# A change to a kernel

A Trainium2 kernel in raw Bass. Each change is traced through the code before it is run; then its result is given, and at the end why.

## The inputs

From the reference program:

~~~python
D_MODEL = 1024
BATCH = 1
SEQ = 512
DEPTH = 1
DEC_BATCH = 1
DEC_SEQ = 256
PAST_LEN = 128
HEAD_DIM = 64
A_Q_HEADS = 8
A_KV_HEADS = 2
A_GROUP = A_Q_HEADS // A_KV_HEADS
B_WINDOWS = (128, 512, 2048)
B_DILATIONS = (1, 4, 16)
B_N_GROUPS = len(B_WINDOWS)
B_HEADS_PER_GROUP = 4
B_HEADS = B_N_GROUPS * B_HEADS_PER_GROUP
D_FF = 4 * D_MODEL
GRID_W = 64
AXIAL_THETA = 10000.0
PARTIAL_THETA = 500000.0
PARTIAL_ROPE_DIM = HEAD_DIM // 4
Q_BLOCK = 128
EPS = 1e-6
A_Q_W = A_Q_HEADS * HEAD_DIM
A_KV_W = A_KV_HEADS * HEAD_DIM
B_W = B_HEADS * HEAD_DIM
B_OUT_W = B_HEADS_PER_GROUP * HEAD_DIM
IN_SPLITS = (A_Q_W, A_KV_W, A_KV_W, B_W, B_W, B_W, D_MODEL, D_MODEL)
IN_W = sum(IN_SPLITS)
kernel_name = "hybrid_axial_gqa_dilated_encoder"
_drawn_inputs = setup_inputs
def setup_inputs(seed: int = 0) -> dict:
    key = jax.random.key(seed)
    ks = jax.random.split(key, 13)
    f32 = jnp.float32
    def w(k, shape, fan_in):
        return jax.random.normal(k, shape, f32) * (fan_in ** -0.5)
    def gain(k, shape):
        return 1.0 + 0.02 * jax.random.normal(k, shape, f32)
    return {
        "x_prompt": jax.random.normal(ks[0], (BATCH, SEQ, D_MODEL), f32),
        "x_sample": jax.random.normal(ks[1], (DEC_BATCH, DEC_SEQ, D_MODEL), f32),
        "w_in": w(ks[2], (DEPTH, D_MODEL, IN_W), D_MODEL),
        "w_a_out": w(ks[3], (DEPTH, A_Q_W, D_MODEL), A_Q_W),
        "w_b_out": w(ks[4], (DEPTH, B_OUT_W, D_MODEL), B_OUT_W),
        "w_out": w(ks[5], (DEPTH, D_MODEL, D_MODEL), D_MODEL),
        "g_mix": gain(ks[6], (DEPTH, D_MODEL)),
        "q_gain": gain(ks[7], (DEPTH, HEAD_DIM)),
        "k_gain": gain(ks[8], (DEPTH, HEAD_DIM)),
        "g_mlp": gain(ks[9], (DEPTH, D_MODEL)),
        "w_up": w(ks[10], (DEPTH, D_MODEL, D_FF), D_MODEL),
        "w_down": w(ks[11], (DEPTH, D_FF, D_MODEL), D_FF),
        "g_final": gain(ks[12], (D_MODEL,)),
    }
def setup_inputs(seed=0):
    import zlib
    import numpy as np
    out = dict(_drawn_inputs(seed))
    spreads = {}
    factors = {'g_mix': 8.0, 'q_gain': 8.0, 'k_gain': 8.0, 'g_mlp': 9.121, 'g_final': 8.251}
    for name, (base, spread) in spreads.items():
        noise = np.random.default_rng([zlib.crc32(name.encode()), seed]).standard_normal(out[name].shape)
        drawn = base * np.exp(spread * noise) if base else spread * noise
        out[name] = __import__('jax').numpy.asarray(drawn.astype(out[name].dtype))
    for name, factor in factors.items():
        out[name] = (out[name] * factor).astype(out[name].dtype)
    return out
~~~

## The kernel

This version passes the check below. Parts that the changes do not touch are left out, as marked.

~~~python
from contextlib import ExitStack
import numpy as np
import concourse.bass as bass
from concourse import mybir
F32 = mybir.dt.float32
F32R = mybir.dt.float32r
ALU = mybir.AluOpType
ACT = mybir.ActivationFunctionType
AX_X = mybir.AxisListType.X
P = 128
D = 1024
KC = D // P
TILES, PROMPT_TILES = 6, 4
TOK = TILES * P
PROMPT, SAMPLE = 512, 256
HALF = TOK // 2
HD = 64
A_HEADS, A_KV, A_GROUP = 8, 2, 4
B_HEADS, B_GROUPS = 4, 3
FF = 4096
COLS = 512
EPS = 1e-6
SCALE = HD ** -0.5
RING = 16
MLP_STEPS = FF // COLS
NEG = -1.0e30
Q_A, K_A, V_A, Q_B, K_B, V_B, G_A, G_B = 0, 512, 640, 768, 1536, 2304, 3072, 4096
GW = B_HEADS * HD
STAT_A = TILES * A_HEADS
STAT_B = TILES * B_HEADS
STATS = STAT_A + B_GROUPS * STAT_B
def weight_blocks():
    def full(name, matrix, col, rows):
        return (name, [[(matrix, k * P, col, COLS)] for k in range(rows // P)])
    def paired(name, cols):
        return (name, [[("w_in", k * P, c, COLS // len(cols)) for c in cols] for k in range(KC)])
# ... lines 37 to 47 left out
    branch_a, band, classes = [], [], []
# ... lines 49 to 60 left out
def make_schedule():
# ... lines 62 to 64 left out
    branch_a, band, classes = attention_units()
    steps, units, finished, turned, fresh = [], [], set(), set(), []
    state = {"cut": 0, "tick": 0}
    def cuts(limit):
        for _ in range(limit):
            n = state["cut"]
            if n < len(owner) and (n < RING or owner[n - RING] in finished):
                steps.append(("hi", n))
                state["cut"] += 1
    def unit(name, i, count, rate=0):
        need = len(owner) - owner[::-1].index(name)
        cuts(max(0, need - state["cut"]))
        assert state["cut"] >= need
        for j in range(rate - 1):
            steps.append(("part", name, i, sizes[name] * j // rate, sizes[name] * (j + 1) // rate))
            attend(1)
        steps.append(("unit", name, i))
        if i == count - 1:
            finished.add(name)
        cuts(2)
    def next_unit():
        if branch_a:
            last_keys = branch_a[0][2][0][1] + branch_a[0][2][0][2] - 1
            return branch_a.pop(0) if ("kva", last_keys) in turned else None
        if classes and ("qk" + classes[0][0], classes[0][1]) in turned:
            return classes.pop(0)
        if band and ("qk0", TILES - 1) in turned:
            return band.pop(0)
        return None
    def attend(count):
        for _ in range(count):
            if branch_a or band or classes:
                new = next_unit()
                if new is None:
                    return
                units.append(new)
            i = state["tick"]
            early = i < len(units) and units[i][0] != "A" and units[i - 2][0] != "A"
            if early:
                steps.append(("scores", i))
            if 0 <= i - 2 < len(units):
                steps.append(("turn_p", i - 2))
            if i < len(units) and not early:
                steps.append(("scores", i))
            if 0 <= i - 3 < len(units):
                steps.append(("pv", i - 3))
            state["tick"] += 1
    waiting = []
    def turn_next():
        b, t = waiting.pop(0)
        steps.append(("turn_qk", b, t))
        fresh.append((b, t))
    def rotated_unit(name, t, rate=0):
        unit(name, t, TILES, rate)
        waiting.append((name, t))
        while len(waiting) > 2:
            turn_next()
    steps.append(("norm", 0))
# ... lines 123 to 127 left out
    steps += [("turn", 1, 0), ("turn", 1, 1), ("part", "qa", 1, 0, 2)]
    for k in range(2, KC - 1):
        cuts(1)
        steps += [("part", "qa", t, k, k + 1) for t in range(2)]
        if k in (3, 5):
            steps.append(("norm", (k + 1) // 2))
    steps += [("turn", 2, 0), ("turn", 2, 1)]
    rotated_unit("qa", 0)
    for t in range(3, TILES):
        if t + 1 < TILES:
            steps.append(("norm", t + 1))
        steps += [("turn", t, 0), ("turn", t, 1)]
        rotated_unit("qa", t - 2)
    rotated_unit("qa", TILES - 2)
    rotated_unit("qa", TILES - 1)
    for name, rate in (("kva", 3), ("qk0", 3), ("v12", 3), ("qk1", 3), ("qk2", 3)):
        for t in range(TILES):
            if name == "v12":
                unit(name, t, TILES, rate)
                if waiting:
                    turn_next()
            else:
                rotated_unit(name, t, rate)
            attend(1)
            turned.update(fresh)
            fresh.clear()
    while waiting:
        turn_next()
        attend(1)
        turned.update(fresh)
        fresh.clear()
    while band:
        attend(1)
    left = iter(range(TILES))
    def attend_or_turn():
        if state["tick"] < len(units) + 3:
            attend(1)
            if state["tick"] == len(units) + 3:
                steps.append(("send_stats",))
        else:
            t = next(left, None)
            if t is not None:
                steps.append(("turn_a", t))
    for i in range(8):
        unit("ga0", i, 8, 2 if state["tick"] < len(units) + 3 else 0)
        attend_or_turn()
        if i in (5, 6):
            attend_or_turn()
    assert not list(left)
    for i in range(8):
        unit("ya0", i, 8)
        if i == 0:
            steps.append(("fetch_stats",))
        if i == 2:
            steps.append(("combine",))
        if i == 6:
            steps.append(("fetch_shares",))
    turns = [("turn_b", s, c) for s in range(2) for c in range(2)]
    for i in range(8):
        unit("gb0", i, 8)
        if i == 0:
            steps.append(("weight",))
        if i in (3, 4, 5, 6):
            steps.append(turns.pop(0))
    for name in ("yb0", "gb1", "yb1", "ga1"):
        for i in range(8):
            unit(name, i, 8)
    after = {0: [0], 1: [1], 2: [2, 4], 3: [3], 4: [5], 5: [6], 7: [7]}
    for i in range(8):
        unit("ya1", i, 8)
        steps += [("split_mix", c) for c in after.get(i, [])]
    steps.append(("load_x",))
    for i in range(TILES):
        unit("wo0", i, TILES)
    for i in range(TILES):
        unit("wo1", i, TILES)
        steps.append(("norm2", i))
# ... lines 205 to 211 left out
class Plan:
    def __init__(self):
        self.blocks, self.units, self.steps = make_schedule()
# ... lines 215 to 233 left out
        for n, c in enumerate(self.chunks):
            self.landed_total[n % RING] += 16 * len(c)
            self.landed.append(self.landed_total[n % RING])
def stat_col(branch, t, h):
    return t * A_HEADS + h if branch == "A" else STAT_A + int(branch) * STAT_B + t * B_HEADS + h
def build(nc, x_prompt, x_sample, w_in, w_a_out, w_b_out, w_out, g_mix, q_gain, k_gain, g_mlp, w_up,
          w_down, g_final, rope_a_tab, rope_b_tab, mask_tab, ident_tab, y_prompt, y_sample):
    plan = Plan()
    blocks, units, steps = plan.blocks, plan.units, plan.steps
    matrices = {"w_in": w_in[0], "w_a_out": w_a_out[0], "w_b_out": w_b_out[0], "w_out": w_out[0]}
    w_up, w_down = w_up[0], w_down[0]
    def x_rows(t):
        return x_prompt[0, t * P:(t + 1) * P, :] if t < PROMPT_TILES \
            else x_sample[0, (t - PROMPT_TILES) * P:(t - PROMPT_TILES + 1) * P, :]
    def y_rows(t):
        return y_prompt[0, t * P:(t + 1) * P, :] if t < PROMPT_TILES \
            else y_sample[0, (t - PROMPT_TILES) * P:(t - PROMPT_TILES + 1) * P, :]
    with ExitStack() as ctx:
        def sb(stack, name, shape, dt=F32):
            return stack.enter_context(nc.sbuf_tensor(name, shape, dt))
        def sem(name):
            return ctx.enter_context(nc.semaphore(name))
# ... lines 256 to 270 left out
        neg_max = sb(ctx, "neg_max", [P, STATS])
        den = sb(ctx, "den", [P, STATS])
        eps = sb(ctx, "eps", [P, 1])
        ssq = sb(ctx, "ssq", [P, 2])
        rms = sb(ctx, "rms", [P, 2])
        qk_ssq = sb(ctx, "qk_ssq", [P, 8])
        qk_rms = sb(ctx, "qk_rms", [P, 8])
        st = ExitStack()
        x_in = sb(st, "x_in", [P, TILES, D])
        gain_bc = sb(st, "gain_bc", [P, D])
        xn = sb(st, "xn", [P, 2, D])
        st.close()
        st = ExitStack()
# ... lines 284 to 290 left out
        rot = sb(st, "rot", [P, 512])
# ... lines 292 to 309 left out
        gate = sb(st, "gate", [P, 4, TOK])
# ... lines 311 to 337 left out
        stats_dram = nc.dram_tensor("stats_scratch", [TOK, 16], F32, kind="Internal").ap()
        weights_dram = nc.dram_tensor("weights_scratch", [TOK, 8], F32, kind="Internal").ap()
        def banks(name):
            return [ctx.enter_context(nc.psum_tensor(f"{name}{i}", [P, 512], F32)) for i in range(2)]
# ... lines 342 to 356 left out
        turned = sem("turned")
        turn_hi = sem("turn_hi")
        turn_free = [sem(f"turn_free{i}") for i in range(2)]
        qk_squares = sem("qk_squares")
        qk_roots = sem("qk_roots")
# ... lines 362 to 364 left out
        maxed = sem("maxed")
# ... lines 366 to 387 left out
        dve_step = sem("dve_step")
        N_UNITS, N_TURNS, N_CHUNKS, N_BLOCKS = len(plan.unit_no), len(plan.turn_no), len(plan.chunks), len(blocks)
        assert N_UNITS % 2 == 0 and len(units) % 2 == 0
        FIRST_SLOT = N_CHUNKS % RING
        assert RING == 2 * KC
        def free_of(sems, n):
            return sems[n % 2], n // 2 + 1
        def wait_bank(eng, sems, n):
            if n >= 2:
                eng.wait_ge(sems[n % 2], n // 2)
        def tokens_of(name, t):
            if name in ("v12", "qk1", "qk2"):
                return slice(t, PROMPT, 4) if t < PROMPT_TILES else slice(PROMPT + t - 4, TOK, 2)
            return slice(t * P, (t + 1) * P)
        def block_end(b):
            name = blocks[b][0]
            return plan.unit_no[("unit", name, 7 if name[0] in "gy" else TILES - 1)] + 1
# ... lines 405 to 407 left out
        def _(sp):
            def load_chunks(ns):
                for n in ns:
                    if n >= RING:
                        sp.wait_ge(unit_done, block_end(plan.owner[n - RING]))
                    at = 0
                    for matrix, row, col, width in plan.chunks[n]:
                        sp.dma_start(ring_whole[:, n % RING, at:at + width],
                                     matrices[matrix][row:row + P, col:col + width]).then_inc(landed[n % RING], 16)
                        at += width
            def load_x(t):
                sp.dma_start(x_in[:, t, :], x_rows(t)).then_inc(x_landed[t], 16)
            load_x(0)
            sp.dma_start(gain_bc[:, :], g_mix[0].partition_broadcast(P)).then_inc(gain_in, 16)
            sp.dma_start(ident[:, :], ident_tab).then_inc(ident_in, 16)
            load_chunks((0, 1))
            load_x(1)
            load_chunks(range(2, KC))
            load_x(2)
            sp.dma_start(rope_raw[:, :, :, :], rope_a_tab).then_inc(rope_in, 16)
            sp.dma_start(qk_gain[:, 0, :], q_gain[0].partition_broadcast(P)).then_inc(rope_in, 16)
            sp.dma_start(qk_gain[:, 1, :], k_gain[0].partition_broadcast(P)).then_inc(rope_in, 16)
            for t in range(3, TILES):
                load_x(t)
            load_chunks(range(KC, 2 * KC))
            sp.dma_start(band_mask[:, :], mask_tab[:, 0:3 * P]).then_inc(tables_in, 16)
            sp.dma_start(class_mask[:, :, :],
                         mask_tab[:, 3 * P:].rearrange("p (m c) -> p m c", m=3)).then_inc(tables_in, 16)
            sp.dma_start(rope_b[:, :, :, :], rope_b_tab).then_inc(tables_in, 16)
            load_chunks(range(2 * KC, N_CHUNKS))
            sp.wait_ge(unit_done, block_end(plan.index["wo0"]))
            with sp.Fori(0, MLP_STEPS) as i:
                for c in range(2 * KC):
                    if c == 0:
                        sp.wait_ge(scored, i * 8 + len(units))
                    if c == KC:
                        sp.wait_ge(unit_done, i * (2 * TILES) + N_UNITS)
                    src = w_up[c * P:(c + 1) * P, bass.ds(i * COLS, COLS)] if c < KC else \
                        w_down[bass.ds(i * COLS + (c % 4) * P, P), (c - KC) // 4 * COLS:((c - KC) // 4 + 1) * COLS]
                    slot = (N_CHUNKS + c) % RING
                    sp.dma_start(ring_whole[:, slot, :], src).then_inc(landed[slot], 16)
            for t in range(TILES):
                sp.wait_ge(y_ready, t + 1)
                sp.dma_start(y_rows(t), x2[:, t, :]).then_inc(y_out, 16)
            sp.wait_ge(y_out, 16 * TILES)
        @block.gpsimd
        def _(pool):
            def cut_lo(slot):
                pool.tensor_tensor(ring_lo[:, slot, :], ring_whole[:, slot, :], ring_hi[:, slot, :].bitcast(F32),
                                   ALU.subtract).then_inc(lo_cut, 1)
            for s in steps:
                if s[0] == "hi":
                    n = s[1]
                    pool.wait_ge(hi_cut, n + 1)
                    cut_lo(n % RING)
                elif s[0] == "split_mix" and s[1] < 4:
                    c = s[1]
                    pool.wait_ge(mix_hi, mix_order.index(c) + 1)
                    pool.tensor_tensor(act_lo[:, c, :], mixed_0[:, c, :], act_hi[:, c, :].bitcast(F32),
                                       ALU.subtract).then_inc(mix_ready_0, 1)
            with pool.Fori(0, MLP_STEPS) as i:
                for c in range(2 * KC):
                    n = N_CHUNKS + c
                    pool.wait_ge(hi_cut, i * (2 * KC) + n + 1)
                    cut_lo(n % RING)
        @block.tensor
        def _(pe):
            def split_product(out, sta, mov, first, last):
                pe.matmul(out, sta[0], mov[0], start=first, stop=False)
                pe.matmul(out, sta[0], mov[1], start=False, stop=False)
                return pe.matmul(out, sta[1], mov[0], start=False, stop=last)
            def ring(slot, cols=slice(0, COLS)):
                return ring_hi[:, slot, cols], ring_lo[:, slot, cols]
            begun = {}
            def unit(name, i, end):
                n = plan.unit_no[("unit", name, i)]
                begin = begun.get(n, 0)
                begun[n] = end
                if begin == 0:
                    wait_bank(pe, unit_free, n)
                out = unit_ps[n % 2]
                first_chunk, size = plan.start[name], plan.size[name]
                token_major = name[:2] not in ("ga", "gb", "ya", "yb")
                if name == "qa" and begin == 0:
                    pe.wait_ge(*free_of(turn_free, plan.turn_no[("turn", i, 1)]))
                if name == "ya0" and i == 0:
                    for t in (TILES - 2, TILES - 1):
                        pe.wait_ge(*free_of(turn_free, plan.turn_no[("turn_a", t)]))
                if name == "yb0" and i == 0:
                    for c in range(2):
                        pe.wait_ge(*free_of(turn_free, plan.turn_no[("turn_b", 1, c)]))
                for k in range(begin, end):
                    if i == 0:
                        pe.wait_ge(lo_cut, first_chunk + k + 1)
                    if name == "wo0" and i == 0:
                        pe.wait_ge(*((mix_ready_0, k + 1) if k < 4 else (mix_ready_1, k - 3)))
                    slot = (first_chunk + k) % RING
                    if token_major:
                        cols = tokens_of(name, i)
                        last = split_product(out[:, :], (act_hi[:, k, cols], act_lo[:, k, cols]), ring(slot),
                                             k == 0, k == size - 1)
                    else:
                        c, h = i // 2, i % 2
                        hi, lo = {"g": (act_hi, act_lo), "a": (oTa_hi, oTa_lo),
                                  "b": (oTb_hi, oTb_lo)}[name[0] if name[0] == "g" else name[1]]
                        cols = slice(h * HALF, (h + 1) * HALF)
                        last = split_product(out[:, 0:HALF], ring(slot, slice(c * P, (c + 1) * P)),
                                             (hi[:, k, cols], lo[:, k, cols]), k == 0, k == size - 1)
                return last
# ... lines 517 to 547 left out
            def turn_p(u):
                n = plan.turn_no[("turn_p", u)]
                width = sum(seg[2] for seg in units[u][2])
                pe.wait_ge(expd, u + 1)
                wait_bank(pe, turn_free, n)
                for b in range(width):
                    last = pe.transpose(turn_ps[n % 2][:, b * P:(b + 1) * P],
                                        probs[:, u % 2, b * P:(b + 1) * P], ident[:, :])
                last.then_inc(turned, 1)
# ... lines 557 to 653 left out
        def _(act):
            act.wait_ge(dve_step, 1)
            class_at = [u for u, (branch, _, _) in enumerate(units) if branch in "12"]
            class_units = [units[u][:2] for u in class_at]
            band_end = max(u for u, unit in enumerate(units) if unit[0] == "0") + 1
            act.activation(rms[:, 0:1], eps[:, :], ACT.Sqrt)
            def cut_hi(slot):
                act.activation(ring_hi[:, slot, :], ring_whole[:, slot, :], ACT.Copy).then_inc(hi_cut, 1)
            def cut_mlp(i, c):
                slot = (N_CHUNKS + c) % RING
                act.wait_ge(landed[slot], i * 16 + (plan.landed_total[slot] + 16))
                cut_hi(slot)
            def norm(x_ap, junk, n):
                act.activation(junk, x_ap, ACT.Square, accum_out=ssq[:, n % 2:n % 2 + 1]).then_inc(squares, 1)
                act.wait_ge(squares, n + 1)
                act.activation(rms[:, n % 2:n % 2 + 1], ssq[:, n % 2:n % 2 + 1], ACT.Sqrt, scale=1.0 / D,
                               bias=eps[:, :]).then_inc(roots, 1)
            def take_unit(name, i):
                n = plan.unit_no[("unit", name, i)]
                bank = unit_ps[n % 2]
                if name in ("qa", "kva", "qk0", "qk1", "qk2"):
                    q = plan.qk_no[("turn_qk", name, i)]
                    act.wait_ge(unit_done, n + 1)
                    if q >= 2:
                        before = next(x for x, m in plan.qk_no.items() if m == q - 2)
                        act.wait_ge(turned, plan.turn_no[before] + 1)
                    if name == "qa":
                        act.activation(tok[:, q % 2, :].rearrange("p (g k d) -> p g k d", g=A_GROUP, k=A_KV),
                                       bank[:, :].rearrange("p (k g d) -> p g k d", k=A_KV, g=A_GROUP),
                                       ACT.Copy).then_inc(unit_free[n % 2], 1)
                    elif name == "kva":
                        act.activation(v_a[:, i, :], bank[:, P:2 * P], ACT.Copy)
                        act.activation(v_b[:, i, 0:GW], bank[:, 2 * P:], ACT.Copy)
                        act.activation(tok[:, q % 2, 0:P], bank[:, 0:P], ACT.Copy).then_inc(unit_free[n % 2], 1)
                    else:
                        act.activation(tok[:, q % 2, :], bank[:, :], ACT.Copy).then_inc(unit_free[n % 2], 1)
                    if name in ("qa", "kva"):
                        nh = A_HEADS if name == "qa" else A_KV
                        act.wait_ge(qk_squares, q + 1)
                        act.activation(qk_rms[:, 0:nh], qk_ssq[:, 0:nh], ACT.Sqrt, scale=1.0 / HD,
                                       bias=eps[:, :]).then_inc(qk_roots, 1)
                elif name == "v12":
                    act.wait_ge(unit_done, n + 1)
                    act.activation(v_b[:, i, GW:], bank[:, :], ACT.Copy).then_inc(unit_free[n % 2], 1)
                elif name[0] == "g":
                    order = ["ga0", "gb0", "gb1", "ga1"].index(name)
                    if order == 0:
                        act.wait_ge(scored, band_end)
                    else:
                        act.wait_ge(*free_of(unit_free, plan.unit_no[("unit", ["ya0", "yb0", "yb1"][order - 1], i)]))
                    act.wait_ge(unit_done, n + 1)
                    act.activation(gate[:, i // 2, i % 2 * HALF:(i % 2 + 1) * HALF], bank[:, 0:HALF], ACT.Exp,
                                   scale=-1.0).then_inc(unit_free[n % 2], 1)
            for s in steps:
                kind = s[0]
# ... lines 709 to 712 left out
                elif kind == "norm":
                    t = s[1]
                    act.wait_ge(x_landed[t], 16)
                    if t >= 2:
                        act.wait_ge(turned, plan.turn_no[("turn", t - 2, 1)] + 1)
                    norm(x_in[:, t, :], xn[:, t % 2, :], t)
                elif kind == "norm2":
                    t = s[1]
                    act.wait_ge(*free_of(unit_free, plan.unit_no[("unit", "wo1", t)]))
                    if t >= 2:
                        act.wait_ge(turned, plan.turn_no[("turn2", t - 2, 1)] + 1)
                    norm(x2[:, t, :], xn2[:, t % 2, :], TILES + t)
                elif kind in ("turn", "turn2"):
                    n, t, half = plan.turn_no[s], s[1], s[2]
                    act.wait_ge(turned, n + 1)
                    act.activation(act_hi[:, 4 * half:4 * half + 4, t * P:(t + 1) * P],
                                   turn_ps[n % 2][:, :].rearrange("p (c t) -> p c t", c=4),
                                   ACT.Copy).then_inc(turn_hi, 1)
                elif kind == "turn_qk":
                    n, name, t = plan.turn_no[s], s[1], s[2]
                    act.wait_ge(turned, n + 1)
                    if name in ("qk1", "qk2"):
                        order = class_units.index((name[2], t))
# ... lines 736 to 753 left out
                elif kind == "scores":
                    u = s[1]
                    branch, t, segs = units[u]
                    act.wait_ge(maxed, u + 1)
                    if branch == "A" and u >= 2:
                        act.wait_ge(turned, plan.turn_no[("turn_p", u - 2)] + 1)
                    src = score_ps[u % 2] if branch == "A" else probs[:, u % 2, :]
                    at = 0
                    for j, (h, k0, nk) in enumerate(segs):
                        col = stat_col(branch, t, h)
                        last = act.activation(probs[:, u % 2, at:at + nk * P], src[:, at:at + nk * P], ACT.Exp,
                                              bias=neg_max[:, col:col + 1], scale=SCALE if branch == "A" else 1.0,
                                              accum_out=den[:, col:col + 1])
                        at += nk * P
                    last.then_inc(expd, 1)
                elif kind == "turn_p":
                    u, n = s[1], plan.turn_no[s]
                    width = P * sum(seg[2] for seg in units[u][2])
                    act.wait_ge(turned, n + 1)
                    if u >= 2:
                        act.wait_ge(out_done, u - 1)
                    act.activation(probsT[:, u % 2, 0:width], turn_ps[n % 2][:, 0:width],
                                   ACT.Copy).then_inc(turn_free[n % 2], 1)
                elif kind == "turn_a":
                    n, t = plan.turn_no[s], s[1]
                    act.wait_ge(turned, n + 1)
                    act.activation(oTa_hi[:, :, t * P:(t + 1) * P],
                                   turn_ps[n % 2][:, :].rearrange("p (c t) -> p c t", c=4),
                                   ACT.Copy).then_inc(turn_hi, 1)
                elif kind == "turn_b":
                    n, seq, c = plan.turn_no[s], s[1], s[2]
                    first, width = (0, PROMPT) if seq == 0 else (PROMPT, SAMPLE)
                    act.wait_ge(turned, n + 1)
                    act.activation(oTb_hi[:, c, first:first + width], turn_ps[n % 2][:, 0:width],
                                   ACT.Copy).then_inc(turn_hi, 1)
# ... lines 789 to 808 left out
                elif kind == "split_mix":
                    c = s[1]
                    act.wait_ge(mixed_done, 2 * c + 2 if c >= 4 else 8)
                    act.wait_ge(unit_done, block_end(plan.index["ga1"]))
                    act.activation(act_hi[:, c, :], mixed[c // 4][:, c % 4, :], ACT.Copy).then_inc(mix_hi, 1)
                elif kind == "hi_up":
# ... lines 815 to 821 left out
            def relus(i):
                for v in range(8):
                    act.wait_ge(scored, i * 8 + (len(units) + v + 1))
                    act.activation(relu[:, v % 2, :], score_ps[v % 2][:, 0:HALF], ACT.Relu).then_inc(relu_done, 1)
                    cut_mlp(i, KC + v)
# ... lines 827 to 834 left out
                if t >= 2:
                    act.wait_ge(y_ready, t - 1)
                norm(x2[:, t, :], xn2[:, t % 2, :], n)
        @block.vector
        def _(dve):
            chain = [0]
            def link(ins):
                chain[0] += 1
                ins.then_inc(dve_step, 1)
                dve.wait_ge(dve_step, chain[0])
            link(dve.memset(eps[:, :], EPS))
            def normed(n, dst, src, gain):
                dve.wait_ge(roots, n + 1)
                link(dve.reciprocal(rms[:, n % 2:n % 2 + 1], rms[:, n % 2:n % 2 + 1]))
                return dve.scalar_tensor_tensor(dst, src, rms[:, n % 2:n % 2 + 1], gain, ALU.mult, ALU.mult)
            def lo_of_turn(n, hi, lo, src):
                return dve.tensor_tensor(lo, src, hi.bitcast(F32), ALU.subtract)
            def rotate_a(name, t):
# ... lines 853 to 856 left out
                buf = tok[:, q % 2, 0:width]
                pos = t % PROMPT_TILES
                cos, sin = (rope_qc, rope_qs) if name == "qa" else (rope_kc, rope_ks)
                dve.wait_ge(*free_of(unit_free, n))
                if q:
                    dve.wait_ge(tok_ready, q)
                link(dve.tensor_tensor(rot[:, 0:width], buf, buf, ALU.mult))
                dve.tensor_reduce(qk_ssq[:, 0:nh], rot[:, 0:width].rearrange("p (h d) -> p h d", d=HD), AX_X,
                                  ALU.add).then_inc(qk_squares, 1)
                dve.wait_ge(qk_roots, q + 1)
                link(dve.reciprocal(qk_rms[:, 0:nh], qk_rms[:, 0:nh]))
                heads = buf.rearrange("p (h d) -> p h d", d=HD)
                link(dve.tensor_tensor(heads, heads, qk_rms[:, 0:nh].unsqueeze(2).broadcast_to([P, nh, HD]), ALU.mult))
                pairs = buf.rearrange("p (h a x e) -> p h a x e", h=nh, a=2, x=2)
                turned_pairs = rot[:, 0:width].rearrange("p (h a x e) -> p h a x e", h=nh, a=2, x=2)
                sines = sin[:, pos, :].rearrange("p (a x e) -> p a x e", a=2, x=2)
                for x in range(2):
                    last = dve.tensor_tensor(turned_pairs[:, :, :, x, :], pairs[:, :, :, 1 - x, :],
                                             sines[:, :, x, :].unsqueeze(1).broadcast_to([P, nh, 2, 16]), ALU.mult)
                link(last)
                link(dve.tensor_tensor(heads, heads, cos[:, pos, :].unsqueeze(1).broadcast_to([P, nh, HD]), ALU.mult))
                dve.tensor_tensor(buf, buf, rot[:, 0:width], ALU.add).then_inc(tok_ready, 1)
            def rotate_b(name, t):
                q = plan.qk_no[("turn_qk", name, t)]
                n = plan.unit_no[("unit", name, t)]
                row = t % PROMPT_TILES if name == "qk0" else 4 + t
                front = tok[:, q % 2, :].rearrange("p (h d) -> p h d", d=HD)[:, :, 0:16]
                other = rot[:, 0:P].rearrange("p (h d) -> p h d", d=16)
                cos = rope_b[:, row, 0, :].unsqueeze(1).broadcast_to([P, 8, 16])
                dve.wait_ge(*free_of(unit_free, n))
                dve.wait_ge(tok_ready, q)
                for x in range(2):
                    last = dve.tensor_tensor(other[:, :, 8 * x:8 * x + 8], front[:, :, 8 - 8 * x:16 - 8 * x],
                                             rope_b[:, row, 1, 8 * x:8 * x + 8].unsqueeze(1)
                                             .broadcast_to([P, 8, 8]), ALU.mult)
                link(last)
                link(dve.tensor_tensor(front, front, cos, ALU.mult))
                dve.tensor_tensor(front, front, other, ALU.add).then_inc(tok_ready, 1)
            def maxima(u):
                branch, t, segs = units[u]
                dve.wait_ge(scored, u + 1)
                ns, width = len(segs), segs[0][2] * P
                col = stat_col(branch, t, segs[0][0])
                cols = neg_max[:, col:col + ns]
                bank = score_ps[u % 2][:, 0:ns * width]
                if branch == "A":
                    link(dve.tensor_reduce(cols, bank.rearrange("p (s w) -> p s w", s=ns), AX_X, ALU.max))
                    dve.tensor_scalar(cols, cols, -SCALE, None, ALU.mult).then_inc(maxed, 1)
                    return
                if u >= 2:
                    dve.wait_ge(turned, plan.turn_no[("turn_p", u - 2)] + 1)
                dst = probs[:, u % 2, 0:ns * width]
                if branch == "0":
                    first = (segs[0][1] - t + 1) * P
# ... lines 911 to 924 left out
                link(dve.tensor_reduce(cols, dst.rearrange("p (s w) -> p s w", s=ns), AX_X, ALU.max))
                dve.tensor_scalar(cols, cols, -1.0, None, ALU.mult).then_inc(maxed, 1)
            def take_out(u):
                branch, t, segs = units[u]
# ... lines 929 to 932 left out
                if branch == "A":
                    link(dve.reciprocal(den[:, col:col + ns], den[:, col:col + ns]))
                    dve.tensor_tensor(o_a[:, t, h * HD:(h + ns) * HD].rearrange("p (s d) -> p s d", d=HD),
                                      src[:, :, h // A_GROUP, :],
                                      den[:, col:col + ns].unsqueeze(2).broadcast_to([P, ns, HD]),
                                      ALU.mult).then_inc(out_read, 1)
                else:
                    dst = o_b[:, int(branch), t, h * HD:(h + ns) * HD].rearrange("p (s d) -> p s d", d=HD)
# ... lines 941 to 943 left out
            for s in steps:
# ... lines 945 to 961 left out
                elif kind == "unit":
# ... lines 963 to 987 left out
                    elif name[0] == "g":
                        part = gate[:, i // 2, i % 2 * HALF:(i % 2 + 1) * HALF]
                        dve.wait_ge(*free_of(unit_free, n))
                        link(dve.tensor_scalar(part, part, 1.0, None, ALU.add))
                        dve.reciprocal(part, part).then_inc(dve_step, 1)
                        chain[0] += 1
                    elif name[0] == "y":
                        c, h = i // 2, i % 2
                        cols = slice(h * HALF, (h + 1) * HALF)
                        into = mixed[int(name[2])][:, c, cols]
                        if i == 0:
                            dve.wait_ge(dve_step, chain[0])
                        dve.wait_ge(unit_done, n + 1)
                        if name in ("ya0", "yb1"):
                            dve.tensor_tensor(into, unit_ps[n % 2][:, 0:HALF], gate[:, c, cols],
                                              ALU.mult).then_inc(unit_free[n % 2], 1)
                        else:
                            part = mix_part[:, i % 2, :]
                            dve.tensor_tensor(part, unit_ps[n % 2][:, 0:HALF], gate[:, c, cols],
                                              ALU.mult).then_inc(unit_free[n % 2], 1)
                            dve.wait_ge(*free_of(unit_free, n))
                            dve.tensor_tensor(into, into, part, ALU.add).then_inc(mixed_done, 1)
# ... lines 1010 to 1020 left out
                elif kind == "send_stats":
                    dve.wait_ge(expd, len(units))
                    for j, (src, g) in enumerate(((neg_max, 1), (neg_max, 2), (den, 1), (den, 2))):
                        first = STAT_A + g * STAT_B
# ... lines 1025 to 1033 left out
                elif kind == "turn_b":
# ... lines 1035 to 1037 left out
                    at = (slice(None), c, slice(first, first + width))
                    lo_of_turn(n, oTb_hi[at], oTb_lo[at], turn_ps[n % 2][:, 0:width]).then_inc(turn_free[n % 2], 1)
                elif kind == "combine":
                    dve.wait_ge(stats_back, 16)
# ... lines 1042 to 1070 left out
            def square_up(i):
                for v in range(8):
                    h, c = v // 4, v % 4
                    cols = slice(h * HALF, (h + 1) * HALF)
                    dve.wait_ge(relu_done, i * 8 + v + 1)
                    dve.scalar_tensor_tensor(usq[:, v % 2, :], score_ps[v % 2][:, 0:HALF], 0.0, relu[:, v % 2, :],
                                             ALU.max, ALU.mult).then_inc(u_squared[v % 2], 1)
                    dve.wait_ge(u_squared[v % 2], i * 4 + v // 2 + 1)
                    dve.tensor_copy(u_hi[:, c, cols], usq[:, v % 2, :]).then_inc(dve_step, 1)
                    dve.wait_ge(dve_step, i * 8 + (chain[0] + v + 1))
                    dve.tensor_tensor(u_lo[:, c, cols], usq[:, v % 2, :], u_hi[:, c, cols].bitcast(F32),
                                      ALU.subtract).then_inc(u_ready, 1)
            def add_down(i, w):
                t, j = w // 2, w % 2
                dve.wait_ge(unit_done, i * (2 * TILES) + (N_UNITS + w + 1))
                part = x2[:, t, j * COLS:(j + 1) * COLS]
                dve.tensor_tensor(part, part, unit_ps[w % 2][:, :], ALU.add).then_inc(unit_free[w % 2], 1)
# ... lines 1088 to 1093 left out
            def output(t):
                normed(2 * TILES + t, x2[:, t, :], x2[:, t, :], gain_fin[:, :]).then_inc(y_ready, 1)
# ... lines 1096 to 1100 left out
def rope_angles(pos, dim, theta):
    freqs = np.float32(theta) ** (-(np.arange(dim // 2, dtype=np.float32) * np.float32(2.0)) / np.float32(dim))
    return pos.astype(np.float32)[:, None] * freqs[None, :].astype(np.float32)
def shape_tables():
    pos = np.arange(PROMPT)
    row, col = rope_angles(pos // 64, HD // 2, 10000.0), rope_angles(pos % 64, HD // 2, 10000.0)
# ... lines 1107 to 1123 left out
_INS = ["x_prompt", "x_sample", "w_in", "w_a_out", "w_b_out", "w_out", "g_mix", "q_gain", "k_gain", "g_mlp",
        "w_up", "w_down", "g_final"]
_TABLES = ["rope_a_tab", "rope_b_tab", "mask_tab", "ident_tab"]
def kernel(**inputs):
# ... lines 1128 to 1132 left out
    for name in _INS + _TABLES:
        a = np.ascontiguousarray(inputs[name] if name in inputs else tables[name])
        arrays[f"in_{name}"] = a
        args.append(nc.dram_tensor(f"in_{name}", a.shape, mybir.dt.from_np(a.dtype), kind="ExternalInput").ap())
    for name, n in (("y_prompt", PROMPT), ("y_sample", SAMPLE)):
        args.append(nc.dram_tensor(name, (1, n, D), F32, kind="ExternalOutput").ap())
# ... lines 1139 to 1142 left out
~~~

## The check

Each version is built for the chip and then run in the instruction-level simulator with its race detector on. The run must end, and the outputs must be finite and agree with the reference within bounds. A version can fail by a data race, a semaphore race, a deadlock, NaN or inf, wrong values, a read of memory that it has not written, or a refusal by the build. The simulator fills memory that was never written with NaN and refuses most reads of bytes that still belong to an earlier tile. The race detector takes semaphore waits and drains, with what follows from them, as order. Queue order serves between TensorE's matmuls and transposes, except in the row-tile case below; on another engine it does not order a compute instruction's write after an earlier compute instruction's read, whatever the distance. It also counts as data races, when nothing orders them, two engines on one PSUM bank and 32-partition quadrant, reads included; two matmuls from different row tiles of one tiling mode into one bank and quadrant; and two Pool instructions in which different Q7 cores both read or both write the same 16 partitions, the cores being counted from each operand's start partition. A wait on an engine's compute instruction covers its earlier compute instructions. Most reads of SBUF or PSUM bytes last written under another tensor's name are refused, padding included.

## Change 1, to the kernel above

~~~diff
--- before.py
+++ after.py
@@ -131,14 +131,14 @@
         steps += [("part", "qa", t, k, k + 1) for t in range(2)]
         if k in (3, 5):
             steps.append(("norm", (k + 1) // 2))
-    steps += [("turn", 2, 0), ("turn", 2, 1)]
+    steps += [("turn", 2, 0), ("turn", 2, 1), ("norm", 4), ("turn", 3, 0), ("turn", 3, 1)]
     rotated_unit("qa", 0)
-    for t in range(3, TILES):
-        if t + 1 < TILES:
-            steps.append(("norm", t + 1))
+    rotated_unit("qa", 1)
+    steps.append(("norm", 5))
+    rotated_unit("qa", 2)
+    for t in range(4, TILES):
         steps += [("turn", t, 0), ("turn", t, 1)]
-        rotated_unit("qa", t - 2)
-    rotated_unit("qa", TILES - 2)
+        rotated_unit("qa", t - 1)
     rotated_unit("qa", TILES - 1)
     for name, rate in (("kva", 3), ("qk0", 3), ("v12", 3), ("qk1", 3), ("qk2", 3)):
         for t in range(TILES):
@@ -151,16 +151,11 @@
             attend(1)
             turned.update(fresh)
             fresh.clear()
-    while waiting:
-        turn_next()
-        attend(1)
-        turned.update(fresh)
-        fresh.clear()
     while band:
         attend(1)
     left = iter(range(TILES))
     def attend_or_turn():
-        if state["tick"] < len(units) + 3:
+        if classes or state["tick"] < len(units) + 3:
             attend(1)
             if state["tick"] == len(units) + 3:
                 steps.append(("send_stats",))
@@ -169,7 +164,11 @@
             if t is not None:
                 steps.append(("turn_a", t))
     for i in range(8):
-        unit("ga0", i, 8, 2 if state["tick"] < len(units) + 3 else 0)
+        if waiting:
+            turn_next()
+        unit("ga0", i, 8, 2 if classes or state["tick"] < len(units) + 3 else 0)
+        turned.update(fresh)
+        fresh.clear()
         attend_or_turn()
         if i in (5, 6):
             attend_or_turn()
@@ -182,20 +181,19 @@
             steps.append(("combine",))
         if i == 6:
             steps.append(("fetch_shares",))
-    turns = [("turn_b", s, c) for s in range(2) for c in range(2)]
-    for i in range(8):
-        unit("gb0", i, 8)
-        if i == 0:
-            steps.append(("weight",))
-        if i in (3, 4, 5, 6):
-            steps.append(turns.pop(0))
-    for name in ("yb0", "gb1", "yb1", "ga1"):
-        for i in range(8):
-            unit(name, i, 8)
-    after = {0: [0], 1: [1], 2: [2, 4], 3: [3], 4: [5], 5: [6], 7: [7]}
-    for i in range(8):
-        unit("ya1", i, 8)
-        steps += [("split_mix", c) for c in after.get(i, [])]
+    def gated(gate, out, lag, behind_gate, behind_out):
+        for i in range(8 + lag):
+            if i < 8:
+                unit(gate, i, 8)
+                steps.extend(behind_gate.get(i, []))
+            if i >= lag:
+                unit(out, i - lag, 8)
+                steps.extend(behind_out.get(i - lag, []))
+    gated("gb0", "yb0", 6, {0: [("weight",)], 2: [("turn_b", 0, 0)], 3: [("turn_b", 1, 0)], 4: [("turn_b", 0, 1)],
+                            5: [("turn_b", 1, 1)]}, {})
+    gated("gb1", "yb1", 3, {}, {})
+    after = {4: [0], 5: [1, 4], 6: [2, 5, 3], 7: [6, 7]}
+    gated("ga1", "ya1", 3, {}, {i: [("split_mix", c) for c in cs] for i, cs in after.items()})
     steps.append(("load_x",))
     for i in range(TILES):
         unit("wo0", i, TILES)
@@ -274,7 +272,10 @@
         ssq = sb(ctx, "ssq", [P, 2])
         rms = sb(ctx, "rms", [P, 2])
         qk_ssq = sb(ctx, "qk_ssq", [P, 8])
-        qk_rms = sb(ctx, "qk_rms", [P, 8])
+        k_rms = sb(ctx, "k_rms", [P, A_KV])
+        q_scale = sb(ctx, "q_scale", [P, STAT_A])
+        eps_q = sb(ctx, "eps_q", [P, 1])
+        qk_sq = sb(ctx, "qk_sq", [P, 512])
         st = ExitStack()
         x_in = sb(st, "x_in", [P, TILES, D])
         gain_bc = sb(st, "gain_bc", [P, D])
@@ -423,12 +424,12 @@
             load_chunks((0, 1))
             load_x(1)
             load_chunks(range(2, KC))
-            load_x(2)
+            for t in range(2, 5):
+                load_x(t)
             sp.dma_start(rope_raw[:, :, :, :], rope_a_tab).then_inc(rope_in, 16)
             sp.dma_start(qk_gain[:, 0, :], q_gain[0].partition_broadcast(P)).then_inc(rope_in, 16)
             sp.dma_start(qk_gain[:, 1, :], k_gain[0].partition_broadcast(P)).then_inc(rope_in, 16)
-            for t in range(3, TILES):
-                load_x(t)
+            load_x(5)
             load_chunks(range(KC, 2 * KC))
             sp.dma_start(band_mask[:, :], mask_tab[:, 0:3 * P]).then_inc(tables_in, 16)
             sp.dma_start(class_mask[:, :, :],
@@ -677,6 +678,11 @@
                     if q >= 2:
                         before = next(x for x, m in plan.qk_no.items() if m == q - 2)
                         act.wait_ge(turned, plan.turn_no[before] + 1)
+                    if name in ("qa", "kva"):
+                        if q:
+                            act.wait_ge(qk_squares, q)
+                        width = COLS if name == "qa" else A_KV * HD
+                        act.activation(qk_sq[:, 0:width], bank[:, 0:width], ACT.Square)
                     if name == "qa":
                         act.activation(tok[:, q % 2, :].rearrange("p (g k d) -> p g k d", g=A_GROUP, k=A_KV),
                                        bank[:, :].rearrange("p (k g d) -> p g k d", k=A_KV, g=A_GROUP),
@@ -688,9 +694,12 @@
                     else:
                         act.activation(tok[:, q % 2, :], bank[:, :], ACT.Copy).then_inc(unit_free[n % 2], 1)
                     if name in ("qa", "kva"):
-                        nh = A_HEADS if name == "qa" else A_KV
                         act.wait_ge(qk_squares, q + 1)
-                        act.activation(qk_rms[:, 0:nh], qk_ssq[:, 0:nh], ACT.Sqrt, scale=1.0 / HD,
+                    if name == "qa":
+                        act.activation(q_scale[:, i * A_HEADS:(i + 1) * A_HEADS], qk_ssq[:, :], ACT.Sqrt,
+                                       bias=eps_q[:, :]).then_inc(qk_roots, 1)
+                    elif name == "kva":
+                        act.activation(k_rms[:, :], qk_ssq[:, 0:A_KV], ACT.Sqrt, scale=1.0 / HD,
                                        bias=eps[:, :]).then_inc(qk_roots, 1)
                 elif name == "v12":
                     act.wait_ge(unit_done, n + 1)
@@ -762,7 +771,8 @@
                     for j, (h, k0, nk) in enumerate(segs):
                         col = stat_col(branch, t, h)
                         last = act.activation(probs[:, u % 2, at:at + nk * P], src[:, at:at + nk * P], ACT.Exp,
-                                              bias=neg_max[:, col:col + 1], scale=SCALE if branch == "A" else 1.0,
+                                              bias=neg_max[:, col:col + 1],
+                                              scale=q_scale[:, col:col + 1] if branch == "A" else 1.0,
                                               accum_out=den[:, col:col + 1])
                         at += nk * P
                     last.then_inc(expd, 1)
@@ -838,11 +848,14 @@
         @block.vector
         def _(dve):
             chain = [0]
+            gate_step = {}
             def link(ins):
                 chain[0] += 1
                 ins.then_inc(dve_step, 1)
                 dve.wait_ge(dve_step, chain[0])
+            dve.memset(eps_q[:, :], HD * EPS)
             link(dve.memset(eps[:, :], EPS))
+            assert SCALE * SCALE * HD == 1
             def normed(n, dst, src, gain):
                 dve.wait_ge(roots, n + 1)
                 link(dve.reciprocal(rms[:, n % 2:n % 2 + 1], rms[:, n % 2:n % 2 + 1]))
@@ -860,13 +873,15 @@
                 dve.wait_ge(*free_of(unit_free, n))
                 if q:
                     dve.wait_ge(tok_ready, q)
-                link(dve.tensor_tensor(rot[:, 0:width], buf, buf, ALU.mult))
-                dve.tensor_reduce(qk_ssq[:, 0:nh], rot[:, 0:width].rearrange("p (h d) -> p h d", d=HD), AX_X,
+                    dve.wait_ge(qk_roots, q)
+                dve.tensor_reduce(qk_ssq[:, 0:nh], qk_sq[:, 0:width].rearrange("p (h d) -> p h d", d=HD), AX_X,
                                   ALU.add).then_inc(qk_squares, 1)
-                dve.wait_ge(qk_roots, q + 1)
-                link(dve.reciprocal(qk_rms[:, 0:nh], qk_rms[:, 0:nh]))
                 heads = buf.rearrange("p (h d) -> p h d", d=HD)
-                link(dve.tensor_tensor(heads, heads, qk_rms[:, 0:nh].unsqueeze(2).broadcast_to([P, nh, HD]), ALU.mult))
+                if name == "kva":
+                    dve.wait_ge(qk_roots, q + 1)
+                    link(dve.reciprocal(k_rms[:, :], k_rms[:, :]))
+                    link(dve.tensor_tensor(heads, heads, k_rms[:, :].unsqueeze(2).broadcast_to([P, nh, HD]),
+                                           ALU.mult))
                 pairs = buf.rearrange("p (h a x e) -> p h a x e", h=nh, a=2, x=2)
                 turned_pairs = rot[:, 0:width].rearrange("p (h a x e) -> p h a x e", h=nh, a=2, x=2)
                 sines = sin[:, pos, :].rearrange("p (a x e) -> p a x e", a=2, x=2)
@@ -876,6 +891,10 @@
                 link(last)
                 link(dve.tensor_tensor(heads, heads, cos[:, pos, :].unsqueeze(1).broadcast_to([P, nh, HD]), ALU.mult))
                 dve.tensor_tensor(buf, buf, rot[:, 0:width], ALU.add).then_inc(tok_ready, 1)
+                if name == "qa":
+                    own = q_scale[:, t * A_HEADS:(t + 1) * A_HEADS]
+                    dve.wait_ge(qk_roots, q + 1)
+                    link(dve.reciprocal(own, own))
             def rotate_b(name, t):
                 q = plan.qk_no[("turn_qk", name, t)]
                 n = plan.unit_no[("unit", name, t)]
@@ -901,7 +920,8 @@
                 bank = score_ps[u % 2][:, 0:ns * width]
                 if branch == "A":
                     link(dve.tensor_reduce(cols, bank.rearrange("p (s w) -> p s w", s=ns), AX_X, ALU.max))
-                    dve.tensor_scalar(cols, cols, -SCALE, None, ALU.mult).then_inc(maxed, 1)
+                    dve.scalar_tensor_tensor(cols, cols, -1.0, q_scale[:, col:col + ns], ALU.mult,
+                                             ALU.mult).then_inc(maxed, 1)
                     return
                 if u >= 2:
                     dve.wait_ge(turned, plan.turn_no[("turn_p", u - 2)] + 1)
@@ -991,12 +1011,12 @@
                         link(dve.tensor_scalar(part, part, 1.0, None, ALU.add))
                         dve.reciprocal(part, part).then_inc(dve_step, 1)
                         chain[0] += 1
+                        gate_step[i] = chain[0]
                     elif name[0] == "y":
                         c, h = i // 2, i % 2
                         cols = slice(h * HALF, (h + 1) * HALF)
                         into = mixed[int(name[2])][:, c, cols]
-                        if i == 0:
-                            dve.wait_ge(dve_step, chain[0])
+                        dve.wait_ge(dve_step, gate_step[i])
                         dve.wait_ge(unit_done, n + 1)
                         if name in ("ya0", "yb1"):
                             dve.tensor_tensor(into, unit_ps[n % 2][:, 0:HALF], gate[:, c, cols],
~~~

### Trace

1. Hunks in order.
- Norm 4 and turn 3 move ahead of qa 0, and norm 5 sits between qa 1 and qa 2 (xn, rms, ssq, turn banks).
- The `while waiting` drain is removed. Its last two `turn_qk` steps move into the ga0 loop, and the tests there gain `classes or`.
- gb0/yb0, gb1/yb1 and ga1/ya1 are interleaved with lags 6, 3 and 3.
- qk_rms is replaced by k_rms [128,2], q_scale [128,48], eps_q and qk_sq [128,512].
- The x loads are reordered.
- ACT squares straight from the unit bank, and the q root goes into q_scale.
- Exp takes q_scale as its scale, and maxima multiplies by it.
- rotate_a drops the q normalisation.
- gate_step replaces the first-unit wait on gates.

2. Early order. Norm 4 waits for `("turn", 2, 1)`, emitted just before it. Norm 5 waits for turn 3, emitted before qa 0. qa 3 needs turn 3, qa 4 needs turn 4 and qa 5 needs turn 5; the loop emits turn 4 before qa 3 and turn 5 before qa 4. Each xn half is rewritten only after the transposes that read it. Buffers of the second stack may overlie x_in and xn, but the lines that place them (284 to 290) are left out.

3. Squares. Can ACT overwrite qk_sq while the previous reduce still reads it? `act.wait_ge(qk_squares, q)` comes before each Square after the first, and q counts qa 0..5 then kva 6..11. DVE reads qk_sq after `free_of(unit_free, n)`, raised by a later ACT copy of the same unit, so the Square is covered. qk_ssq is rewritten after `dve.wait_ge(qk_roots, q)`. All these sets are ordered.

4. Scale value. sqrt(sum + 64·eps), inverted, equals (1/8)/sqrt(mean + eps), which is SCALE times the norm factor. Head order: Square reads the bank in k g d order, so column h = 4k+g, and `stat_col` uses t·8+h. These agree. The factor is positive, so negating the raw maximum times q_scale is the right bias. The DVE reciprocal is linked and precedes `maxed`, which ACT awaits. eps_q is written before the eps memset whose dve_step ACT awaits. A [P,1] scale operand for ACTIVATE is allowed by the Trainium skill's ScalarE page.

5. The ga0 loop needs running by hand. How many units are unassigned when it starts? While attends succeed, `state["tick"]` equals `len(units)`. In the qk2 loop the turn order is: qk2 0 turns (qk1,4), qk2 1 turns (qk1,5), qk2 2 turns (qk2,0), and so on to qk2 5 turning (qk2,3). The last `attend(1)` precedes `turned.update(fresh)`. So after the loop (2,3) is turned but unassigned, and (2,4) and (2,5) sit in `waiting`.

6. attention_units is partly left out, so the counts are checked against the passing version. Take one unit per class tile, as 4 heads by 128 columns fill a 512-column bank. If band were nonempty at `while band`, the old version would leave it with every unit assigned and tick = L, where L is the final `len(units)`. Old ga0 would then go: i=0 middle L+1, end L+2; i=1 middle L+3; its `attend_or_turn` would skip `send_stats`. As that version passes, band must be empty there, and the remainder is (2,3), (2,4), (2,5).

7. Old version with that remainder, tick L−3. The drain turns (qk2,4), attends (2,3) for L−2, turns (qk2,5), attends (2,4) for L−1. ga0 i=0: middle attends (2,5) for L, end L+1. i=1: middle L+2, end L+3, reached inside `attend_or_turn`, so `send_stats` is appended. This agrees with its passing.

8. New version, tick L−3.
- i=0: `turn_next` turns (qk2,4); rate is 2; the middle attend takes (2,3), L−2. After `turned.update`, the end attend takes (2,4), L−1.
- i=1: `turn_next` turns (qk2,5), still only in `fresh`. The middle attend calls `next_unit`, finds it not in `turned`, branch_a and band empty, and returns without a tick. After the update the end attend takes (2,5): tick L, `len(units)` L.
- i=2: middle L+1, end L+2. The test against L+3 fails to match.
- i=3: `state["tick"] < len(units) + 3` holds, so rate is 2 and the middle attend inside `unit` brings tick to L+3. Then `attend_or_turn` sees `classes` empty and tick not below L+3, so it goes to the `turn_a` branch.

`send_stats` is appended nowhere else in the printed schedule.

9. Does an assert stop it? `turn_a` gets calls at i=3..7 plus two extras, 7 calls for 6 tiles, so `assert not list(left)` holds. If the remainder were only (2,4) and (2,5), i=0 and i=1 would each take one at the end, and i=1 would still finish at L. The outcome is the same.

10. What follows: `fetch_stats` and `combine` are still emitted after ya0 0 and ya0 2. DVE's `combine` begins with `dve.wait_ge(stats_back, 16)`. The statistics stores to stats_dram belong to `send_stats`, as does the preparation after `dve.wait_ge(expd, len(units))`. The handler for the fetch is left out. A fetch that waits for the store's or DVE's completion never starts, so `combine` waits for ever; `weight`, `turn_b` and then PE's yb0 follow it into the stall. If the fetch had no such wait, it would read unwritten DRAM instead.

11. Remaining places. In the interleaved gates, gate_step[i] is overwritten by the next gate only after the matching y unit is emitted, because each `gated` call finishes before the next. gb1 i waits on yb0 i, and ga1 i on yb1 i. The `turn_b` steps are in place by gb0 5, ahead of yb0 0 at trip 6. No fault appears there.

12. Weighing: the arithmetic and the new buffers close, but the parity change in ga0 drops `send_stats` from the schedule. This is fixed at plan time, not dependent on timing. The likeliest first symptom is a hang at `combine`; a read of unwritten scratch is the lesser alternative, and the unseen unit counts leave a small chance of a different parity.

Verdict before the run: it deadlocks (chance of passing: 14 in 100).

### Result

The version deadlocked.

~~~text
DeadlockException: Deadlock detected!
simulate(): machine quiescent with 64 timeline(s) still parked — deadlock:
  core 0 I-227: parked on SemWait { wait: SyncWait { sync_type: semaphore, id: 132, ant_name: Some("unit_done"), wait_mode: sem_ge_imm, wait_value: Some(52), wait_reg: None }, receive_overhead_ns: 0 }
  core 0 I-3379: parked on SemWait { wait: SyncWait { sync_type: semaphore, id: 134, ant_name: Some("unit_free1"), wait_mode: sem_ge_imm, wait_value: Some(24), wait_reg: None }, receive_overhead_ns: 29 }
~~~

## Trying a fix

Steps 8 and 10 found it. `unit_free1` at 24 needs unit 47, ya0 3, which DVE frees only after `combine`; `unit_done` at 52 is the end of ya0. A repair must emit `send_stats` whichever attend finishes; before the first `turn_a` both parities meet.

~~~diff
--- before.py
+++ after.py
@@ -158,7 +158,7 @@
         if classes or state["tick"] < len(units) + 3:
             attend(1)
-            if state["tick"] == len(units) + 3:
+        else:
+            if ("send_stats",) not in steps:
                 steps.append(("send_stats",))
-        else:
             t = next(left, None)
             if t is not None:
~~~

The first call that finds `classes` empty and the tick at its end now appends `send_stats` once, by step 8 at ga0 3, before `fetch_stats` and after every class unit. Seven calls still cover six `turn_a` steps. The main risk lies behind the hang: `turn_b` now runs in the order (0,0), (1,0), (0,1), (1,1), and its left-out handlers may count in the old order. The interleaved gates have not run to their end either. Chance of passing: 72 in 100.

The patched version passed the check.

The pass confirms that the missing `send_stats` step was the fault, and the patch cures it, though the patched version was not run on a chip. It adds no wait beyond those that the restored step brings, and undoes no hunk of the change; had the end attend made the last tick, the step would come one call later than before. The feared count in the `turn_b` handlers was a guess at left-out lines and did not show. No other printed step hangs on an exact tick value.

## Why change 1 failed

A step that later steps wait on has to enter the schedule whichever caller makes the last tick. The rule comes from the code: `unit("ga0", ...)` at rate 2 advances the same counter as `attend_or_turn`. Before the change the last tick happened to fall inside `attend_or_turn`, so the exact test held. The kernel would likely hang on a chip too: the Trainium skill's page on hangs lists unsatisfiable semaphore waits as a cause (not run).

The trace in hindsight. Step 8 decided it: the recount from L−3 through i=3 holds, and the patched version, which restores only the missing step, passes. Step 10 has one false detail, that PE's yb0 is where PE joins the stall. PE stops earlier, at ya0 5 (unit 49). Steps 6 and 7 rested partly on the left-out `attention_units` and on the earlier version's passing; step 10 guessed at the left-out part of the `send_stats` handler and at the fetch handler. The result settles its doubt between a hang and a read of unwritten scratch: it hangs.

To carry over. When a schedule generator emits a one-time step on an exact counter value, and another call path also advances that counter, recount the ticks by hand after any change to when work becomes ready, and see which path makes the last tick.
